# A change to a kernel

A Trainium2 kernel in raw Bass for eight cores. Each change is traced through the code before it is run; then its result is given, and at the end why.

## The inputs

From the reference program:

~~~python
D_MODEL = 2048
BATCH = 4
SEQ = 4096
DEPTH = 1
HEAD_DIM = 128
D_ATTN = D_MODEL // 2
N_ATTN_HEADS = D_ATTN // HEAD_DIM
D_GMLP = D_MODEL - D_ATTN
N_GMLP_HEADS = D_GMLP // HEAD_DIM
D_MIX = D_ATTN + D_GMLP
CHUNK = 128
Q_BLOCK = 128
D_FF = 4 * D_MODEL
EPS = 1e-6
def setup_inputs(seed: int = 0) -> dict:
    key = jax.random.key(seed)
    ks = jax.random.split(key, 20)
    L = DEPTH
    nrm = jax.random.normal
    x = nrm(ks[0], (BATCH, SEQ, D_MODEL), jnp.float32)
    norm_mix_g = 1.0 + 0.02 * nrm(ks[1], (L, D_MODEL), jnp.float32)
    w_qkv = nrm(ks[2], (L, D_MODEL, 3 * D_ATTN), jnp.float32) * D_MODEL ** -0.5
    w_f = nrm(ks[3], (L, D_MODEL, N_ATTN_HEADS), jnp.float32) * 0.1 * D_MODEL ** -0.5
    w_g = nrm(ks[4], (L, D_MODEL, 2 * D_GMLP), jnp.float32) * D_MODEL ** -0.5
    w_in = jnp.concatenate([w_qkv, w_f, w_g], axis=-1)
    b_f = jax.random.uniform(ks[5], (L, N_ATTN_HEADS), jnp.float32, 1.0, 5.0)
    gmlp_ln_g = 1.0 + 0.02 * nrm(ks[6], (L, D_GMLP), jnp.float32)
    gmlp_ln_b = 0.02 * nrm(ks[7], (L, D_GMLP), jnp.float32)
    w_s = nrm(ks[8], (L, N_GMLP_HEADS, CHUNK, CHUNK), jnp.float32) * CHUNK ** -0.5
    b_s = 1.0 + 0.1 * nrm(ks[9], (L, N_GMLP_HEADS, CHUNK), jnp.float32)
    attn_out_g = 1.0 + 0.02 * nrm(ks[10], (L, D_ATTN), jnp.float32)
    gmlp_out_g = 1.0 + 0.02 * nrm(ks[11], (L, D_GMLP), jnp.float32)
    w_out = nrm(ks[12], (L, D_MIX, D_MODEL), jnp.float32) * D_MIX ** -0.5
    norm_ffn_g = 1.0 + 0.02 * nrm(ks[13], (L, D_MODEL), jnp.float32)
    w_ff1 = nrm(ks[14], (L, D_MODEL, D_FF), jnp.float32) * D_MODEL ** -0.5
    w_ff2 = nrm(ks[15], (L, D_FF, D_MODEL), jnp.float32) * D_FF ** -0.5
    norm_final_g = 1.0 + 0.02 * nrm(ks[16], (D_MODEL,), jnp.float32)
    return {"x": x, "norm_mix_g": norm_mix_g, "w_in": w_in, "b_f": b_f,
            "gmlp_ln_g": gmlp_ln_g, "gmlp_ln_b": gmlp_ln_b, "w_s": w_s, "b_s": b_s,
            "attn_out_g": attn_out_g, "gmlp_out_g": gmlp_out_g, "w_out": w_out,
            "norm_ffn_g": norm_ffn_g, "w_ff1": w_ff1, "w_ff2": w_ff2,
            "norm_final_g": norm_final_g}
~~~

## The kernel

This version passes the check below. Parts that the changes do not touch are left out, as marked.

~~~python
import contextlib
import numpy as np
import concourse.bass as bass
import concourse.mybir as mybir
from concourse.bass_utils import run_bass_kernel_spmd
F32 = mybir.dt.float32
BF16 = mybir.dt.bfloat16
U8 = mybir.dt.uint8
I32 = mybir.dt.int32
AF = mybir.ActivationFunctionType
ALU = mybir.AluOpType
BIG = 30000.0
EPS = 1e-6
GELU = AF.Gelu_apprx_tanh
DM = 2048
NH = 8
DFF = 8192
NCH = 4
KC = DM // 128
DA = NH * 128
EC = 2 * NH
NOWN = NCH * 512
# ... lines 23 to 26 left out
NDG = DM // 512
NFG = DFF // 2048
# ... lines 29 to 32 left out
class Arena:
# ... lines 34 to 38 left out
        self.off = 0
        self.n = 0
    def alloc(self, name, shape, dtype):
        nb = (4 if dtype == F32 else 2) * int(np.prod(shape[1:]))
        off = (self.off + 31) // 32 * 32
        assert off + nb <= self.size, "SBUF arena overflow at %s: %d + %d > %d" % (name, off, nb, self.size)
        self.n += 1
        t = self.nc.alloc_sbuf_tensor_at("%s_%d" % (name, self.n), list(shape), dtype, offset=self.base + off)
        self.off = off + nb
        return t
class Chain:
    def __init__(self, e, sem):
        self.e, self.sem, self.n = e, sem, 0
    def did(self, ins):
        ins.then_inc(self.sem, 1)
        self.n += 1
    def settle(self):
        self.e.wait_ge(self.sem, self.n)
def build():
    nc = bass.Bass("TRN2", target_bir_lowering=False)
    def din(name, shape):
        return nc.dram_tensor(name, list(shape), F32, kind="ExternalInput").ap()
    x_own = din("x_own", [NOWN, DM])
# ... lines 62 to 69 left out
    gfin_d = din("gfin", [1, DM])
# ... lines 71 to 77 left out
    out_d = nc.dram_tensor("out", [NOWN, DM], F32, kind="ExternalOutput").ap()
    def dscr(name, shape):
        return nc.dram_tensor(name, list(shape), BF16, kind="Internal").ap()
# ... lines 81 to 83 left out
    MTs = dscr("MTs", [EC, 128, NOWN])
# ... lines 85 to 90 left out
    pieces = {}
    def mk_piece(name, src):
        pieces[name] = (dscr("wb_" + name, [128, 16, 512]), src.rearrange("(c p) n -> p c n", p=128))
    out_names = ["out%d" % d for d in range(NDG)]
    cast_order = list(out_names)
    for dg in range(NDG):
        mk_piece(out_names[dg], w_out[:, dg * 512:(dg + 1) * 512])
    for fg in range(NFG):
        for fq in range(4):
            c0 = fg * 2048 + fq * 512
            mk_piece("ff1_%d_%d" % (fg, fq), w_ff1[:, c0:c0 + 512])
            cast_order.append("ff1_%d_%d" % (fg, fq))
        for dg in range(NDG):
            mk_piece("ff2_%d_%d" % (fg, dg), w_ff2[fg * 2048:(fg + 1) * 2048, dg * 512:(dg + 1) * 512])
# ... lines 105 to 128 stand in the diff
    ones_f = A.alloc("ones_f", [128, 128], F32)
    ones_b = A.alloc("ones_b", [128, 128], BF16)
    tri_f = A.alloc("tri_f", [128, 128], F32)
    tri_b = A.alloc("tri_b", [128, 128], BF16)
    par = A.alloc("par", [128, 4], F32)
    g1col = A.alloc("g1col", [128, KC], F32)
    g2col = A.alloc("g2col", [128, KC], F32)
# ... lines 136 to 144 left out
    RR = A.alloc("RR", [128, 2, NOWN // 128], F32)
# ... lines 146 to 149 left out
    W = [A.alloc("W%d" % i, [128, KC, 512], BF16) for i in range(4)]
# ... lines 151 to 155 left out
    A.off = vst_off
# ... lines 157 to 160 left out
    A.off = ut_off
    wsTf = A.alloc("wsTf", [128, NH, 128], F32)
    A.off = ut_end
# ... lines 164 to 171 left out
    A.off = x_off
# ... lines 173 to 179 left out
    A.off = mark
# ... lines 181 to 188 left out
    gates_end = A.off
# ... lines 190 to 192 left out
    Dm = A.alloc("Dm", [128, 3, NOWN // 128, 128], BF16)
    Fqb = [A.alloc("Fqb%d" % i, [128, NOWN], F32) for i in range(2)]
    NSB = 4
    Tb = [A.alloc("Tb%d" % i, [128, 512], F32) for i in range(NSB)]
    Pb = [A.alloc("Pb%d" % i, [128, 512], BF16) for i in range(NSB)]
    Lc = [A.alloc("Lc%d" % i, [128, 512], F32) for i in range(2)]
# ... lines 199 to 213 stand in the diff
    ost = [A.alloc("ost%d" % i, [128, DM], F32) for i in range(2)]
    assert A.off <= end_off
    A.off = end_off
    rj_off = A.off
    junk2 = A.alloc("junk2", [128, DM], BF16)
# ... lines 219 to 224 stand in the diff
    PS_T, PS_R, PS_F, PS_SQ = (0, 1), (2, 3, 4, 5), 6, 0
    use_no = {}
    use_by = []
    use_cnt = []
    n_by = {"D": 0, "A": 0}
    def then_use(kind, t, pi, b):
        by = "D" if kind in "kq" else "A"
        n_by[by] += 1
        use_no[kind, t, pi, b] = len(use_by)
        use_by.append(by)
        use_cnt.append(n_by[by])
# ... lines 236 to 274 left out
    for qi in range(NCH):
        unit_end.append(8 * (qi + 1) + (unit_end[-1] if unit_end else 0))
    n_head = NI // NH
    masks_to = []
    for it in items:
        masks_to.append((masks_to[-1] if masks_to else 0) + (it[6] is not None))
    NU = NH * NCH
    def geom(it):
        h, qi, n, nkb, s, masked, dg = it
        c0 = 0 if dg is None else dg * 128
        return c0, 512 - c0, qi * 512 + c0
    with contextlib.ExitStack() as es:
        def sem(name):
            return es.enter_context(nc.semaphore(name))
# ... lines 289 to 295 stand in the diff
        s_hb = [[sem("head%d_%s" % (i, k)) for k in ("k", "v", "q")] for i in range(2)]
        s_ast = [sem("ast_out%d" % i) for i in range(2)]
        s_gfin, s_mT = sem("gfin"), sem("mT")
        s_x1 = [sem("x1_%d" % i) for i in range(2)]
        s_out = [sem("out%d" % i) for i in range(2)]
        s_pool0, s_cst = sem("pool_consts"), sem("dve_consts")
        s_mm, s_f, s_tr = sem("group_done"), sem("f_done"), sem("transposed")
        s_mix, s_ssq = sem("mixed"), sem("ssq_done")
        s_evD, s_evA, s_fe, s_hT = sem("emptied_dve"), sem("emptied_act"), sem("f_emptied"), sem("hT_ready")
        s_sq, s_xn, s_dv = sem("x_squared"), sem("x_normed"), sem("dve_chain")
        s_vln, s_t1, s_gm, s_sqb, s_mw, s_ssqe = sem("vln"), sem("t1"), sem("gm"), sem("gm_squared"), sem("mst_written"), sem("ssq_emptied")
        s_lfe, s_lfl, s_cum, s_FH = sem("gate_exp"), sem("gate_log"), sem("gate_cum"), sem("FH_ready")
        s_S, s_T, s_P, s_M, s_PV = sem("S"), sem("T"), sem("P"), sem("P_masked"), sem("PV")
        s_Dm, s_fqp, s_Fqb = sem("Dm"), sem("Fq_psum"), sem("Fqb")
        s_lnl = sem("ln_sums")
        s_lc, s_an, s_asq, s_astw, s_ssqa, s_ssqd = sem("Lc"), sem("an"), sem("asq"), sem("ast"), sem("ssqa"), sem("ssqa_added")
        s_RR = sem("RR")
        s_op, s_ope = sem("outproj"), sem("outproj_added")
        s_f1, s_relu, s_aT = sem("ff1"), sem("relu"), sem("aT")
        s_f2, s_f2e = sem("ff2"), sem("ff2_added")
        s_h2s, s_h2n, s_tr2, s_h2T = sem("x1_squared"), sem("x1_normed"), sem("x1_transposed"), sem("h2T")
        s_fs, s_fo = sem("final_squared"), sem("final_out")
        block = es.enter_context(nc.Block())
        s_done = {"op": s_op, "f1": s_f1, "f2": s_f2}
# ... lines 320 to 332 left out
        def attention_over(e):
            e.wait_ge(s_PV, NI)
            e.wait_ge(s_P, NI)
            e.wait_ge(s_lc, NU)
            e.wait_ge(s_ssqd, NU)
            e.wait_ge(s_RR, 1)
            e.wait_ge(s_ast[0], 16 * (NU // 2))
            e.wait_ge(s_ast[1], 16 * (NU // 2))
        @block.sync
        def _(e):
            for dst, src in ((par[:, 0:1], par_d[:]), (g1col[:], g1col_d[:]), (g2col[:], g2col_d[:]), (gacol[:], gacol_d[:]),
                             (ggcol[:], ggcol_d[:]), (bfb[:], bf_d[0:1, :].partition_broadcast(128)), (wsTf[:], wsT_d[:])):
                e.dma_start(out=dst, in_=src).then_inc(s_const, 16)
            for n in range(4 * NT):
                tt, b = ORDER[n // 4], n % 4
                src, r0 = (x_own, tt * 512) if tt < NCH else (x_ext, (tt - NCH) * 512)
                if n >= 2:
                    e.wait_ge(s_xn, n - 1)
                e.dma_start(out=xin[n % 2][:], in_=src[r0 + b * 128:r0 + (b + 1) * 128, :]).then_inc(s_x[n % 2], 16)
            e.wait_ge(s_xn, 4 * NT)
            e.wait_ge(s_tr, 8 * NT)
# ... lines 354 to 368 stand in the diff
                i = h % 2
                if h >= 2:
                    e.wait_ge(s_PV, (h - 1) * n_head)
# ... lines 372 to 398 stand in the diff
        @block.tensor
# ... lines 400 to 409 stand in the diff
            def x_transpose(oi, b, half):
                n = 8 * oi + 2 * b + half
                e.wait_ge(s_xn, 4 * oi + b + 1)
                if n >= 2:
                    e.wait_ge(s_hT, n - 1)
                for c in range(8):
                    k = half * 8 + c
                    ins = e.transpose(out=psb(PS_T[half])[:, c * 128:(c + 1) * 128], in_=xnb[b][:, k * 128:(k + 1) * 128], identity=ident_b[:])
                ins.then_inc(s_tr, 1)
            def by_feature(kind, t, pi, j, hTt):
# ... lines 420 to 423 left out
                for c in range(KC):
                    ins = e.matmul(ps[PS_R[n % 4]][:], lhsT=W[w_slot[name]][:, c, j * 128:(j + 1) * 128], rhs=hTt[:, c, :], start=(c == 0), stop=(c == KC - 1))
                ins.then_inc(s_mm, 1)
            def by_token(kind, t, pi, b, hTt):
# ... lines 428 to 431 left out
                for c in range(KC):
                    ins = e.matmul(ps[PS_R[n % 4]][:], lhsT=hTt[:, c, b * 128:(b + 1) * 128], rhs=W[w_slot[name]][:, c, :], start=(c == 0), stop=(c == KC - 1))
                ins.then_inc(s_mm, 1)
            def mix(g):
                e.wait_ge(s_vln, g + 1)
                for hh in range(2):
# ... lines 438 to 440 left out
                    for j in range(4):
                        h = hh * 4 + j
                        ins = e.matmul(ps[bank][:, j * 128:(j + 1) * 128], lhsT=vln[g % 2][:, h * 128:(h + 1) * 128], rhs=wsT[:, h, :], start=True, stop=True)
                    ins.then_inc(s_mix, 1)
            def gm_squares(g):
                e.wait_ge(s_sqb, 2 * g + 2)
                for h in range(NH):
                    ins = e.matmul(ps[PS_SQ][:, g:g + 1], lhsT=sqb[:, g % 2, h, :], rhs=ones_b[:, 0:1], start=(h == 0), stop=(h == NH - 1))
                ins.then_inc(s_ssq, 1)
# ... lines 450 to 452 left out
            for oi in range(NT):
# ... lines 454 to 465 left out
                for b in range(4):
                    for c in range(KC):
                        ins = e.matmul(ps[PS_F][:, b * NH:(b + 1) * NH], lhsT=hTt[:, c, b * 128:(b + 1) * 128], rhs=Wf[:, c, :],
                                       start=(c == 0), stop=(c == KC - 1))
                ins.then_inc(s_f, 1)
# ... lines 471 to 494 left out
            e.matmul(ps[0][:, 0:NBLK * NH], lhsT=tri_f[:], rhs=LF[:].rearrange("p s h -> p (s h)"), start=True, stop=True).then_inc(s_cum, 1)
            e.matmul(ps[1][:, 0:NBLK * NH], lhsT=ones_f[:], rhs=LF[:].rearrange("p s h -> p (s h)"), start=True, stop=True).then_inc(s_cum, 1)
            def Fq_chunk(h, qc, bank):
# ... lines 498 to 500 left out
                for x in range(3):
                    ins = e.matmul(ps[bank][:], lhsT=ones_b[:], rhs=Dm[:, x, qc * 4:(qc + 1) * 4, :].rearrange("p b t -> p (b t)"),
                                   start=(x == 0), stop=(x == 2))
                ins.then_inc(s_fqp, 1)
            def S(g):
                h, qi, n, nkb, s, masked, dg = items[g]
# ... lines 507 to 514 left out
            def attn_squares(u):
                e.wait_ge(s_asq, u + 1)
                la = PS_O[u % 2][1]
                for b in range(4):
                    ins = e.matmul(ps[la][:, b:b + 1], lhsT=asq[u % 2][:, b * 128:(b + 1) * 128], rhs=ones_b[:, 0:1], start=True, stop=True)
                ins.then_inc(s_ssqa, 1)
# ... lines 521 to 525 left out
            for g, (h, qi, n, nkb, s, masked, dg) in enumerate(items):
# ... lines 527 to 546 left out
                if dg is not None:
# ... lines 548 to 551 left out
                e.matmul(ps[oa][:, c0:c0 + N], lhsT=Vh[h % 2][:, s, :], rhs=pb[:, 0:N], start=(n == 0), stop=(n == nkb - 1))
                e.matmul(ps[la][:, c0:c0 + N], lhsT=ones_b[:], rhs=pb[:, 0:N], start=(n == 0), stop=(n == nkb - 1)).then_inc(s_PV, 1)
            attn_squares(NU - 1)
            def outproj(tt):
                e.wait_ge(s_mT, 16 * (tt + 1))
                if tt == 0:
# ... lines 558 to 586 stand in the diff
                    e.wait_ge(s_ope, 16 * (tt + 1))
                for fq in range(4):
                    slot = piece()
                    for j in range(4):
                        n = (tt * NFG + fg) * 16 + fq * 4 + j
                        if n >= 4:
                            e.wait_ge(s_relu, n - 3)
                        for c in range(KC):
                            ins = e.matmul(ps[n % 4][:], lhsT=slot[:, c, j * 128:(j + 1) * 128], rhs=h2T[:, c, :], start=(c == 0), stop=(c == KC - 1))
# ... lines 596 to 612 stand in the diff
                    if fg + 1 < NFG:
                        ff1(tt, fg + 1)
# ... lines 615 to 622 stand in the diff
                n = 4 * oi + b
                e.wait_ge(s_x[n % 2], 16 * (n // 2 + 1))
                if n >= 1:
                    e.wait_ge(s_sq, n)
                e.activation(out=junk[:], in_=xin[n % 2][:], func=AF.Square, accum_out=st4[:, b:b + 1]).then_inc(s_sq, 1)
            n_kst = [0]
# ... lines 629 to 633 left out
            def from_bank(kind, t, pi, b, out, func):
                n = use_no[kind, t, pi, b]
                e.wait_ge(s_mm, n + 1)
                e.activation(out=out, in_=ps[PS_R[n % 4]][:], func=func).then_inc(s_evA, 1)
            def gm_square(g):
                if g >= 2:
                    e.wait_ge(s_ssq, g - 1)
                for hh in range(2):
                    e.wait_ge(s_gm, 2 * g + hh + 1)
                    e.activation(out=sqb[:, g % 2, hh * 4:(hh + 1) * 4, :], in_=t1[hh][:], func=AF.Square).then_inc(s_sqb, 1)
# ... lines 644 to 666 left out
            def gm_store(t):
                e.wait_ge(s_mw, 8 * (t + 1))
                e.dma_start(out=MTs[NH:2 * NH, :, t * 512:(t + 1) * 512].rearrange("h p t -> p h t"), in_=mst[:]).then_inc(s_mst, 16)
# ... lines 670 to 694 left out
            def Fq_copy(h, qc, bank):
                e.wait_ge(s_fqp, NQC * h + qc + 1)
                e.activation(out=Fqb[h % 2][:, qc * 512:(qc + 1) * 512], in_=ps[bank][:], func=AF.Copy).then_inc(s_Fqb, 1)
            def unit_sums(u):
# ... lines 699 to 701 left out
                e.activation(out=Lc[u % 2][:], in_=ps[PS_O[u % 2][1]][:], func=AF.Ln).then_inc(s_lnl, 1)
# ... lines 703 to 714 left out
                e.activation(out=Pb[g % NSB][:, 0:N], in_=Tb[g % NSB][:, 0:N], func=AF.Exp, bias=bias, scale=1.0).then_inc(s_P, 1)
                if u >= 1 and n == 1:
                    unit_sums(u - 1)
                if qi == 1 and 4 <= n < 4 + NQC and h + 1 < NH:
                    Fq_copy(h + 1, n - 4, PS_O[(u + 1) % 2][1])
            unit_sums(NU - 1)
# ... lines 721 to 727 stand in the diff
                        e.wait_ge(s_fs, 4 * (tt - 1))
                    if b >= 1:
                        e.wait_ge(s_h2s, 4 * tt + b)
                    e.activation(out=junk2[:], in_=x1b[tt % 2][:, b, :], func=AF.Square, accum_out=st8[:, b:b + 1]).then_inc(s_h2s, 1)
            def relu(tt, fg):
                if fg == 0:
                    e.wait_ge(s_h2s, 4 * (tt + 1))
# ... lines 735 to 763 stand in the diff
            def rsqrt(dst, src, n, last):
                ta, tb = rsA[:, 0:n], rsB[:, 0:n]
                own.did(e.tensor_single_scalar(out=ta.bitcast(I32), in_=src.bitcast(I32), scalar=1, op=ALU.arith_shift_right))
                own.settle()
                own.did(e.tensor_scalar(out=dst.bitcast(I32), in0=ta.bitcast(I32), scalar1=-1.0, scalar2=float(0x5f3759df), op0=ALU.mult, op1=ALU.add))
                own.settle()
                for i in range(3):
                    own.did(e.tensor_tensor(out=tb, in0=dst, in1=dst, op=ALU.mult))
                    own.settle()
                    own.did(e.tensor_tensor(out=tb, in0=tb, in1=src, op=ALU.mult))
                    own.settle()
                    own.did(e.tensor_scalar(out=tb, in0=tb, scalar1=-0.5, scalar2=1.5, op0=ALU.mult, op1=ALU.add))
                    own.settle()
                    ins = e.tensor_tensor(out=dst, in0=dst, in1=tb, op=ALU.mult)
                    if i == 2 and last is not None:
                        ins.then_inc(last, 1)
                    else:
                        own.did(ins)
                        own.settle()
            def x_norm(oi, b):
# ... lines 784 to 790 left out
                e.tensor_scalar(out=xnb[b][:], in0=xin[n % 2][:], scalar1=st4[:, 4 + b:5 + b], scalar2=None, op0=ALU.mult).then_inc(s_xn, 1)
            def hT_from_psum(oi):
                for b in range(4):
                    for half in range(2):
                        e.wait_ge(s_tr, 8 * oi + 2 * b + half + 1)
                        e.tensor_tensor(out=hT[oi % 4][:, half * 8:half * 8 + 8, b * 128:(b + 1) * 128],
                                        in0=psb(PS_T[half])[:, 0:1024].rearrange("p (c t) -> p c t", c=8),
                                        in1=g1col[:, half * 8:half * 8 + 8].unsqueeze(2).to_broadcast([128, 8, 128]), op=ALU.mult).then_inc(s_hT, 1)
            n_kst = [0]
            def to_kst(kind, t, pi, j):
# ... lines 801 to 806 left out
                e.tensor_copy(out=kst[k % 2][:, j, :], in_=ps[PS_R[n % 4]][:]).then_inc(s_evD, 1)
            e.wait_ge(s_pool0, 4)
            e.tensor_copy(out=ident_b[:], in_=ident_f[:]).then_inc(s_cst, 1)
# ... lines 810 to 813 left out
            e.tensor_scalar(out=par[:, 1:2], in0=par[:, 0:1], scalar1=-1.0, scalar2=1.0, op0=ALU.mult, op1=ALU.add).then_inc(s_cst, 1)
            e.tensor_scalar(out=par[:, 2:3], in0=par[:, 0:1], scalar1=-1.0, scalar2=BIG, op0=ALU.add, op1=ALU.mult).then_inc(s_cst, 1)
            e.tensor_tensor(out=wsT[:], in0=wsTf[:], in1=tri_f[:].unsqueeze(1).to_broadcast([128, NH, 128]), op=ALU.mult).then_inc(s_cst, 1)
# ... lines 817 to 820 left out
            for oi, tt in enumerate(ORDER):
# ... lines 822 to 829 left out
                e.tensor_tensor(out=LF[:, tt * 4:(tt + 1) * 4, :], in0=ps[PS_F][:, 0:4 * NH].rearrange("p (b h) -> p b h", b=4),
                                in1=bfb[:].unsqueeze(1).to_broadcast([128, 4, NH]), op=ALU.add).then_inc(s_fe, 1)
# ... lines 832 to 925 left out
            def T(g):
                h, qi, n, nkb, s, masked, dg = items[g]
# ... lines 928 to 933 left out
                e.scalar_tensor_tensor(out=Tb[g % NSB][:, 0:N], in0=ps[PS_S[g % NSB]][:, 0:N], scalar=SCALE, in1=Fqb[h % 2][:, q0:q0 + N],
                                       op0=ALU.mult, op1=ALU.add).then_inc(s_T, 1)
            def unit_out(u):
# ... lines 937 to 940 left out
                e.tensor_tensor(out=an[u % 2][:], in0=ps[oa][:], in1=Lc[u % 2][:], op=ALU.mult).then_inc(s_an, 1)
# ... lines 942 to 945 left out
                e.tensor_tensor(out=SSQ[:, 0, qi * 4:(qi + 1) * 4], in0=SSQ[:, 0, qi * 4:(qi + 1) * 4], in1=ps[la][:, 0:4], op=ALU.add).then_inc(s_ssqd, 1)
            T(0)
            T(1)
            for g, (h, qi, n, nkb, s, masked, dg) in enumerate(items):
# ... lines 950 to 952 left out
                if dg is not None:
                    e.wait_ge(s_P, g + 1)
                    pb = Pb[g % NSB]
                    e.tensor_tensor(out=pb[:, 0:128], in0=pb[:, 0:128], in1=tri_b[:], op=ALU.mult).then_inc(s_M, 1)
# ... lines 957 to 960 left out
            e.wait_ge(s_ssqe, 1)
            own.did(e.tensor_scalar(out=RR0[:], in0=SSQ[:], scalar1=1.0 / DA, scalar2=EPS, op0=ALU.mult, op1=ALU.add))
            own.settle()
            rsqrt(RR[:].rearrange("p a b -> p (a b)"), RR0[:].rearrange("p a b -> p (a b)"), 2 * (NOWN // 128), s_RR)
            attention_over(e)
# ... lines 966 to 998 stand in the diff
                        e.wait_ge(s_out[i], 16 * 2 * tt)
                if fg >= 2:
# ... lines 1001 to 1032 stand in the diff
                    if fg + 1 < NFG:
# ... lines 1034 to 1044 stand in the diff
            own.did(e.memset(ones_f[:], 1.0))
            own.did(e.memset(ident_f[:], 1.0))
            own.settle()
            own.did(e.affine_select(out=ident_f[:], in_=ident_f[:], pattern=[[-1, 128]], compare_op=ALU.is_equal, fill=0.0, base=0, channel_multiplier=1))
            own.did(e.affine_select(out=tri_f[:], in_=ones_f[:], pattern=[[1, 128]], compare_op=ALU.is_ge, fill=0.0, base=0, channel_multiplier=-1))
            def load_w(name):
# ... lines 1051 to 1054 left out
            def cast(count, after, every):
                for i in range(count):
# ... lines 1057 to 1059 left out
                    e.dma_start(out=pieces[name][0][:], in_=pieces[name][1]).then_inc(s_cast[name], 16)
# ... lines 1061 to 1073 left out
            def gate_diagonals(h):
                if h >= 1:
                    e.wait_ge(s_fqp, NQC * h)
                for x in range(3):
                    e.tensor_tensor(out=Dm[:, x], in0=ident_b[:].unsqueeze(1).to_broadcast([128, NOWN // 128, 128]),
                                    in1=FH[:, x, :, h:h + 1].to_broadcast([128, NOWN // 128, 128]), op=ALU.mult).then_inc(s_Dm, 1)
            def unit_store(u):
# ... lines 1081 to 1085 left out
                e.tensor_tensor(out=asq[u % 2][:], in0=an[u % 2][:], in1=an[u % 2][:], op=ALU.mult).then_inc(s_asq, 1)
                e.tensor_scalar(out=ast[u % 2][:], in0=an[u % 2][:], scalar1=gacol[:, h:h + 1], scalar2=1.0, op0=ALU.mult, op1=ALU.mult).then_inc(s_astw, 1)
                e.wait_ge(s_astw, u + 1)
                e.dma_start(out=MTs[h, :, qi * 512:(qi + 1) * 512], in_=ast[u % 2][:]).then_inc(s_ast[u % 2], 16)
# ... lines 1090 to 1139 left out
~~~

## The check

Each version is built for the chip and then run in the instruction-level simulator with its race detector on. The run must end, and the outputs must be finite and agree with the reference within bounds. A version can fail by a data race, a semaphore race, a deadlock, NaN or inf, wrong values, a read of memory that it has not written, or a refusal by the build. The simulator fills memory that was never written with NaN and refuses most reads of bytes that still belong to an earlier tile.

## Change 1, to the kernel above

~~~diff
--- before.py
+++ after.py
@@ -105,24 +105,40 @@
             cast_order.append("ff2_%d_%d" % (fg, dg))
     ring_order = []
     done = {"op": 0, "f1": 0, "f2": 0}
-    def then_piece(name, by, groups):
-        done[by] += groups
-        ring_order.append((name, by, done[by]))
-    def out_pieces():
-        for name in out_names:
-            then_piece(name, "op", 4)
-    out_pieces()
+    n_slot = [0] * 5
+    n_ring = [0]
+    def then_piece(name, by, upto, slot=None):
+        if slot is None:
+            slot = n_ring[0] % 3
+            n_ring[0] += 1
+        n_slot[slot] += 1
+        ring_order.append((name, slot, n_slot[slot], by, upto))
+    def pieces_in_turn(names, by):
+        for name in names:
+            done[by] += 4
+            then_piece(name, by, done[by])
+    def pieces_at_once(names, by, at, slot):
+        for i, name in enumerate(names):
+            then_piece(name, by, done[by] + 13 + i, slot if i == at else None)
+        done[by] += 16
+    pieces_at_once(out_names, "op", 3, 3)
     for tt in range(NCH):
-        for fq in range(4):
-            then_piece("ff1_0_%d" % fq, "f1", 4)
+        pieces_in_turn(["ff1_0_%d" % fq for fq in range(4)], "f1")
         for fg in range(NFG):
             if fg + 1 < NFG:
-                for fq in range(4):
-                    then_piece("ff1_%d_%d" % (fg + 1, fq), "f1", 4)
+                pieces_in_turn(["ff1_%d_%d" % (fg + 1, fq) for fq in range(4)], "f1")
             if fg == NFG - 1 and tt + 1 < NCH:
-                out_pieces()
-            for dg in range(NDG):
-                then_piece("ff2_%d_%d" % (fg, dg), "f2", 4)
+                pieces_in_turn(out_names, "op")
+            if fg == NFG - 1 and tt == NCH - 1:
+                pieces_at_once(["ff2_%d_%d" % (fg, dg) for dg in range(NDG)], "f2", 2, 4)
+            else:
+                pieces_in_turn(["ff2_%d_%d" % (fg, dg) for dg in range(NDG)], "f2")
+    def out_stage(tt, b):
+        return (ost_last if tt == NCH - 1 else ost)[b % 2]
+    def by_block(at_once):
+        return [(dg, b) for b in range(4) for dg in range(NDG)] if at_once else [(dg, b) for dg in range(NDG) for b in range(4)]
+    op_order = [by_block(tt == 0) for tt in range(NCH)]
+    f2_order = [[by_block(tt == NCH - 1 and fg == NFG - 1) for fg in range(NFG)] for tt in range(NCH)]
     A = Arena(nc, 207 * 1024)
     ident_f = A.alloc("ident_f", [128, 128], F32)
     ident_b = A.alloc("ident_b", [128, 128], BF16)
@@ -199,15 +215,19 @@
     an = [A.alloc("an%d" % i, [128, 512], F32) for i in range(2)]
     asq = [A.alloc("asq%d" % i, [128, 512], BF16) for i in range(2)]
     ast = [A.alloc("ast%d" % i, [128, 512], BF16) for i in range(2)]
+    attn_end = A.off
     A.off = mark
-    wring = [A.alloc("wring%d" % i, [128, 16, 512], BF16) for i in range(3)]
-    gfin_b = A.alloc("gfin_b", [128, DM], F32)
+    x1_1_off = A.off
+    wring3 = A.alloc("wring3", [128, 16, 512], BF16)
+    A.off = x1_1_off
+    x1_1 = A.alloc("x1_1", [128, 4, DM], F32)
+    h2T = A.alloc("h2T", [128, KC, 512], BF16)
     mT = A.alloc("mT", [128, EC, 512], BF16)
-    x1b = [A.alloc("x1_%d" % i, [128, 4, DM], F32) for i in range(2)]
-    h2T = A.alloc("h2T", [128, KC, 512], BF16)
     at_off = A.off
     aT = [A.alloc("aT%d" % i, [128, 16, 512], BF16) for i in range(2)]
     end_off = A.off
+    A.off = at_off
+    ost_last = [A.alloc("ost_last%d" % i, [128, DM], F32) for i in range(2)]
     A.off = at_off
     xnb2 = [A.alloc("xnb2_%d" % i, [128, DM], BF16) for i in range(4)]
     A.off = at_off + 16 * 512 * 2
@@ -219,6 +239,14 @@
     A.off = rj_off
     rtmp = [A.alloc("rtmp%d" % i, [128, 512], F32) for i in range(2)]
     st8 = A.alloc("st8", [128, 16], F32)
+    assert A.off >= attn_end
+    x1_0_off = A.off
+    wring4 = A.alloc("wring4", [128, 16, 512], BF16)
+    A.off = x1_0_off
+    x1_0 = A.alloc("x1_0", [128, 4, DM], F32)
+    x1b = [x1_0, x1_1]
+    gfin_b = A.alloc("gfin_b", [128, DM], F32)
+    wring = [A.alloc("wring%d" % i, [128, 16, 512], BF16) for i in range(3)] + [wring3, wring4]
     ps = [nc.alloc_psum_tensor("ps%d" % i, [128, 512], F32) for i in range(8)]
     def psb(i):
         return ps[i][:].bitcast(BF16)
@@ -289,7 +317,7 @@
         s_cast = {name: sem("cast_" + name) for name in cast_order}
         s_const, s_gconst = sem("consts"), sem("gmlp_consts")
         s_w = {name: sem("w_" + name) for name in list(w_slot) + ["f"]}
-        s_ring = [sem("ring%d" % i) for i in range(3)]
+        s_ring = [sem("ring%d" % i) for i in range(5)]
         s_x = [sem("xin%d" % i) for i in range(2)]
         s_kst = [sem("kst%d" % i) for i in range(2)]
         s_vst, s_mst = sem("vst"), sem("mst")
@@ -354,15 +382,19 @@
             for dst, src in ((lng_b[:], lng_d[0:1, :].partition_broadcast(128)), (lnb_b[:], lnb_d[0:1, :].partition_broadcast(128)),
                              (bsb[:].rearrange("p h t -> p (h t)"), bs_d[0:1, :].partition_broadcast(128))):
                 e.dma_start(out=dst, in_=src).then_inc(s_gconst, 16)
-            ring = [0]
+            ring, last = [0], {}
             def fill_ring(upto):
                 while ring[0] < min(upto, len(ring_order)):
-                    k = ring[0]
-                    name = ring_order[k][0]
+                    name, slot, n, by, until = ring_order[ring[0]]
                     e.wait_ge(s_cast[name], 16)
-                    if k >= 3:
-                        e.wait_ge(s_done[ring_order[k - 3][1]], ring_order[k - 3][2])
-                    e.dma_start(out=wring[k % 3][:], in_=pieces[name][0][:]).then_inc(s_ring[k % 3], 16)
+                    if slot in last:
+                        e.wait_ge(s_done[last[slot][0]], last[slot][1])
+                    elif slot == 3:
+                        attention_over(e)
+                    elif slot == 4:
+                        e.wait_ge(s_fo, 4 * (NCH - 1))
+                    e.dma_start(out=wring[slot][:], in_=pieces[name][0][:]).then_inc(s_ring[slot], 16)
+                    last[slot] = (by, until)
                     ring[0] += 1
             projections_over(e)
             def load_head(h):
@@ -372,27 +404,33 @@
                 e.dma_start(out=KTh[i][:], in_=KTs[h, :, :]).then_inc(s_hb[i][0], 16)
                 e.dma_start(out=Vh[i][:], in_=Vs[:, h * 128:(h + 1) * 128].rearrange("(s p) d -> p s d", p=128)).then_inc(s_hb[i][1], 16)
                 e.dma_start(out=QTh[i][:], in_=QTs[h, :, :]).then_inc(s_hb[i][2], 16)
-            for h in range(NH):
+            def load_merged(tt):
+                if tt >= 1:
+                    e.wait_ge(s_op, 16 * tt)
+                e.dma_start(out=mT[:], in_=MTs[:, :, tt * 512:(tt + 1) * 512].rearrange("c p t -> p c t")).then_inc(s_mT, 16)
+            def load_x1(tt):
+                if tt == 1:
+                    e.wait_ge(s_op, 16)
+                if tt >= 2:
+                    e.wait_ge(s_fo, 4 * (tt - 1))
+                e.dma_start(out=x1b[tt % 2][:], in_=x_own[tt * 512:(tt + 1) * 512, :].rearrange("(b p) d -> p b d", p=128)).then_inc(s_x1[tt % 2], 16)
+            load_head(0)
+            load_head(1)
+            load_x1(0)
+            e.dma_start(out=gfin_b[:], in_=gfin_d[0:1, :].partition_broadcast(128)).then_inc(s_gfin, 16)
+            fill_ring(3)
+            for h in range(2, NH):
                 load_head(h)
             attention_over(e)
-            e.dma_start(out=gfin_b[:], in_=gfin_d[0:1, :].partition_broadcast(128)).then_inc(s_gfin, 16)
-            def load_inputs(tt):
-                if tt >= 1:
-                    e.wait_ge(s_op, NDG * 4 * tt)
-                if tt >= 2:
-                    e.wait_ge(s_fo, 4 * (tt - 1))
-                e.dma_start(out=mT[:], in_=MTs[:, :, tt * 512:(tt + 1) * 512].rearrange("c p t -> p c t")).then_inc(s_mT, 16)
-                e.dma_start(out=x1b[tt % 2][:], in_=x_own[tt * 512:(tt + 1) * 512, :].rearrange("(b p) d -> p b d", p=128)).then_inc(s_x1[tt % 2], 16)
-            load_inputs(0)
-            pos = 0
-            fill_ring(pos + 6)
-            pos += 4
+            load_merged(0)
+            pos = 4
             for tt in range(NCH):
                 if tt + 1 < NCH:
-                    load_inputs(tt + 1)
-                per = 8 * NFG + (4 if tt + 1 < NCH else 0)
-                pos += per
-                fill_ring(pos + 2)
+                    fill_ring(pos + 12)
+                    load_merged(tt + 1)
+                    fill_ring(pos + 16)
+                    load_x1(tt + 1)
+                pos += 8 * NFG + (4 if tt + 1 < NCH else 0)
             fill_ring(len(ring_order))
             for i in range(2):
                 e.wait_ge(s_out[i], 16 * (2 * NCH))
@@ -400,10 +438,10 @@
         def _(e):
             ring = [0]
             def piece():
-                k = ring[0]
+                name, slot, n, by, until = ring_order[ring[0]]
                 ring[0] += 1
-                e.wait_ge(s_ring[k % 3], 16 * (k // 3 + 1))
-                return wring[k % 3]
+                e.wait_ge(s_ring[slot], 16 * n)
+                return wring[slot]
             def bank_free(n):
                 if n >= 4:
                     e.wait_ge(s_evD if use_by[n - 4] == "D" else s_evA, use_cnt[n - 4])
@@ -558,29 +596,31 @@
                     e.wait_ge(s_ssqd, NU)
                 else:
                     e.wait_ge(s_relu, 64 * tt)
-                for dg in range(NDG):
-                    slot = piece()
-                    for b in range(4):
-                        n = (tt * NDG + dg) * 4 + b
-                        pa, pg = 2 * (n % 2), 2 * (n % 2) + 1
-                        if n >= 2:
-                            e.wait_ge(s_ope, n - 1)
-                        for c in range(NH):
-                            e.matmul(ps[pa][:], lhsT=mT[:, c, b * 128:(b + 1) * 128], rhs=slot[:, c, 0:512], start=(c == 0), stop=(c == NH - 1))
-                        for c in range(NH):
-                            ins = e.matmul(ps[pg][:], lhsT=mT[:, NH + c, b * 128:(b + 1) * 128], rhs=slot[:, NH + c, 0:512], start=(c == 0), stop=(c == NH - 1))
-                        ins.then_inc(s_op, 1)
-            def x1_transposes(tt):
-                for b in range(4):
-                    e.wait_ge(s_h2n, 4 * tt + b + 1)
-                    for half in range(2):
-                        n = 8 * tt + 2 * b + half
-                        if n >= 2:
-                            e.wait_ge(s_h2T, n - 1)
-                        for c in range(8):
-                            k = half * 8 + c
-                            ins = e.transpose(out=psb(4 + half)[:, c * 128:(c + 1) * 128], in_=xnb2[b][:, k * 128:(k + 1) * 128], identity=ident_b[:])
-                        ins.then_inc(s_tr2, 1)
+                slot = {}
+                for i, (dg, b) in enumerate(op_order[tt]):
+                    n = 16 * tt + i
+                    pa, pg = 2 * (n % 2), 2 * (n % 2) + 1
+                    if dg not in slot:
+                        slot[dg] = piece()
+                    if n >= 2:
+                        e.wait_ge(s_ope, n - 1)
+                    for c in range(NH):
+                        e.matmul(ps[pa][:], lhsT=mT[:, c, b * 128:(b + 1) * 128], rhs=slot[dg][:, c, 0:512], start=(c == 0), stop=(c == NH - 1))
+                    for c in range(NH):
+                        ins = e.matmul(ps[pg][:], lhsT=mT[:, NH + c, b * 128:(b + 1) * 128], rhs=slot[dg][:, NH + c, 0:512], start=(c == 0), stop=(c == NH - 1))
+                    ins.then_inc(s_op, 1)
+                    if tt == 0 and dg == NDG - 1 and b >= 1:
+                        x1_transpose(0, b - 1, 0)
+                        x1_transpose(0, b - 1, 1)
+            def x1_transpose(tt, b, half):
+                n = 8 * tt + 2 * b + half
+                e.wait_ge(s_h2n, 4 * tt + b + 1)
+                if n >= 2:
+                    e.wait_ge(s_h2T, n - 1)
+                for c in range(8):
+                    k = half * 8 + c
+                    ins = e.transpose(out=psb(4 + half)[:, c * 128:(c + 1) * 128], in_=xnb2[b][:, k * 128:(k + 1) * 128], identity=ident_b[:])
+                ins.then_inc(s_tr2, 1)
             def ff1(tt, fg):
                 if fg == 0:
                     e.wait_ge(s_h2T, 8 * (tt + 1))
@@ -596,17 +636,21 @@
                         ins.then_inc(s_f1, 1)
             def ff2(tt, fg):
                 e.wait_ge(s_aT, (tt * NFG + fg + 1) * 16)
-                for dg in range(NDG):
-                    slot = piece()
-                    for b in range(4):
-                        n = (tt * NFG + fg) * 16 + dg * 4 + b
-                        if n >= 2:
-                            e.wait_ge(s_f2e, n - 1)
-                        for c in range(16):
-                            ins = e.matmul(ps[6 + n % 2][:], lhsT=aT[fg % 2][:, c, b * 128:(b + 1) * 128], rhs=slot[:, c, 0:512], start=(c == 0), stop=(c == 15))
-                        ins.then_inc(s_f2, 1)
+                slot = {}
+                for i, (dg, b) in enumerate(f2_order[tt][fg]):
+                    n = (tt * NFG + fg) * 16 + i
+                    if dg not in slot:
+                        slot[dg] = piece()
+                    if n >= 2:
+                        e.wait_ge(s_f2e, n - 1)
+                    for c in range(16):
+                        ins = e.matmul(ps[6 + n % 2][:], lhsT=aT[fg % 2][:, c, b * 128:(b + 1) * 128], rhs=slot[dg][:, c, 0:512], start=(c == 0), stop=(c == 15))
+                    ins.then_inc(s_f2, 1)
+                    if fg == NFG - 1 and tt + 1 < NCH and 4 <= i < 12:
+                        x1_transpose(tt + 1, (i - 4) // 2, (i - 4) % 2)
             outproj(0)
-            x1_transposes(0)
+            x1_transpose(0, 3, 0)
+            x1_transpose(0, 3, 1)
             for tt in range(NCH):
                 ff1(tt, 0)
                 for fg in range(NFG):
@@ -615,8 +659,6 @@
                     if fg == NFG - 1 and tt + 1 < NCH:
                         outproj(tt + 1)
                     ff2(tt, fg)
-                if tt + 1 < NCH:
-                    x1_transposes(tt + 1)
         @block.scalar
         def _(e):
             def x_square(oi, b):
@@ -721,7 +763,7 @@
             attention_over(e)
             def x1_square(tt):
                 for b in range(4):
-                    e.wait_ge(s_ope, 16 * tt + 12 + b + 1)
+                    e.wait_ge(s_ope, 16 * tt + op_order[tt].index((NDG - 1, b)) + 1)
                     if tt >= 1:
                         e.wait_ge(s_aT, 64 * tt)
                     if tt >= 2:
@@ -735,29 +777,36 @@
                     if tt >= 1:
                         e.wait_ge(s_fs, 4 * tt)
                 for i in range(16):
+                    if tt >= 1 and fg == 0 and 1 <= i <= 4:
+                        out_store(tt - 1, i - 1)
                     n = (tt * NFG + fg) * 16 + i
                     e.wait_ge(s_f1, n + 1)
                     if n >= 2:
                         e.wait_ge(s_aT, n - 1)
                     e.activation(out=rtmp[n % 2][:], in_=ps[n % 4][:], func=AF.Relu).then_inc(s_relu, 1)
-            def final(tt):
-                for b in range(4):
-                    e.wait_ge(s_f2e, 64 * tt + 60 + b + 1)
-                    if b >= 1:
-                        e.wait_ge(s_fs, 4 * tt + b)
-                    elif tt + 1 < NCH:
-                        e.wait_ge(s_h2s, 4 * tt + 8)
-                    e.activation(out=junk2[:], in_=x1b[tt % 2][:, b, :], func=AF.Square, accum_out=st8[:, 8 + b:9 + b]).then_inc(s_fs, 1)
-                    e.wait_ge(s_fo, 4 * tt + b + 1)
-                    r0 = tt * 512 + b * 128
-                    e.dma_start(out=out_d[r0:r0 + 128, :], in_=ost[b % 2][:]).then_inc(s_out[b % 2], 16)
+            def final_square(tt, b):
+                e.wait_ge(s_f2e, 64 * tt + 48 + f2_order[tt][NFG - 1].index((NDG - 1, b)) + 1)
+                if b >= 1:
+                    e.wait_ge(s_fs, 4 * tt + b)
+                elif tt + 1 < NCH:
+                    e.wait_ge(s_h2s, 4 * tt + 8)
+                else:
+                    e.wait_ge(s_aT, 64 * NCH)
+                e.activation(out=junk2[:], in_=x1b[tt % 2][:, b, :], func=AF.Square, accum_out=st8[:, 8 + b:9 + b]).then_inc(s_fs, 1)
+            def out_store(tt, b):
+                e.wait_ge(s_fo, 4 * tt + b + 1)
+                r0 = tt * 512 + b * 128
+                e.dma_start(out=out_d[r0:r0 + 128, :], in_=out_stage(tt, b)[:]).then_inc(s_out[b % 2], 16)
             x1_square(0)
             for tt in range(NCH):
                 for fg in range(NFG):
                     relu(tt, fg)
                 if tt + 1 < NCH:
                     x1_square(tt + 1)
-                final(tt)
+                for b in range(4):
+                    final_square(tt, b)
+                    if tt == NCH - 1:
+                        out_store(tt, b)
         @block.vector
         def _(e):
             own = Chain(e, s_dv)
@@ -966,33 +1015,36 @@
             def outproj_add(tt):
                 x1 = x1b[tt % 2]
                 e.wait_ge(s_x1[tt % 2], 16 * (tt // 2 + 1))
-                for dg in range(NDG):
-                    for b in range(4):
-                        n = (tt * NDG + dg) * 4 + b
-                        pa, pg = 2 * (n % 2), 2 * (n % 2) + 1
-                        bi = tt * 4 + b
-                        xs = x1[:, b, dg * 512:(dg + 1) * 512]
-                        e.wait_ge(s_op, n + 1)
-                        own.did(e.scalar_tensor_tensor(out=xs, in0=ps[pa][:], scalar=RR[:, 0, bi:bi + 1], in1=xs, op0=ALU.mult, op1=ALU.add))
-                        own.settle()
-                        e.scalar_tensor_tensor(out=xs, in0=ps[pg][:], scalar=RR[:, 1, bi:bi + 1], in1=xs, op0=ALU.mult, op1=ALU.add).then_inc(s_ope, 1)
-            def x1_norm(tt):
-                x1 = x1b[tt % 2]
-                if tt >= 1:
+                for i, (dg, b) in enumerate(op_order[tt]):
+                    n = 16 * tt + i
+                    pa, pg = 2 * (n % 2), 2 * (n % 2) + 1
+                    bi = tt * 4 + b
+                    xs = x1[:, b, dg * 512:(dg + 1) * 512]
+                    e.wait_ge(s_op, n + 1)
+                    own.did(e.scalar_tensor_tensor(out=xs, in0=ps[pa][:], scalar=RR[:, 0, bi:bi + 1], in1=xs, op0=ALU.mult, op1=ALU.add))
+                    own.settle()
+                    e.scalar_tensor_tensor(out=xs, in0=ps[pg][:], scalar=RR[:, 1, bi:bi + 1], in1=xs, op0=ALU.mult, op1=ALU.add).then_inc(s_ope, 1)
+                    if tt == 0 and b >= 1:
+                        if dg == 0:
+                            x1_scale(0, b - 1, 1)
+                        if dg == 1:
+                            x1_norm(0, b - 1)
+                        if b >= 2 and dg >= 2:
+                            h2T_from_psum(0, b - 2, dg - 2)
+            def x1_scale(tt, b, n):
+                e.wait_ge(s_h2s, 4 * tt + b + n)
+                own.did(e.tensor_scalar(out=st8[:, b:b + n], in0=st8[:, b:b + n], scalar1=1.0 / DM, scalar2=EPS, op0=ALU.mult, op1=ALU.add))
+                own.settle()
+                rsqrt(st8[:, 4 + b:4 + b + n], st8[:, b:b + n], n, None)
+            def x1_norm(tt, b):
+                if b == 0 and tt >= 1:
                     e.wait_ge(s_f2, (tt * NFG - 1) * 16)
-                for b in range(4):
-                    e.wait_ge(s_h2s, 4 * tt + b + 1)
-                    own.did(e.tensor_scalar(out=st8[:, b:b + 1], in0=st8[:, b:b + 1], scalar1=1.0 / DM, scalar2=EPS, op0=ALU.mult, op1=ALU.add))
-                    own.settle()
-                    rsqrt(st8[:, 4 + b:5 + b], st8[:, b:b + 1], 1, None)
-                    e.tensor_scalar(out=xnb2[b][:], in0=x1[:, b, :], scalar1=st8[:, 4 + b:5 + b], scalar2=None, op0=ALU.mult).then_inc(s_h2n, 1)
-            def h2T_from_psum(tt):
-                for b in range(4):
-                    for half in range(2):
-                        e.wait_ge(s_tr2, 8 * tt + 2 * b + half + 1)
-                        e.tensor_tensor(out=h2T[:, half * 8:half * 8 + 8, b * 128:(b + 1) * 128],
-                                        in0=psb(4 + half)[:, 0:1024].rearrange("p (c t) -> p c t", c=8),
-                                        in1=g2col[:, half * 8:half * 8 + 8].unsqueeze(2).to_broadcast([128, 8, 128]), op=ALU.mult).then_inc(s_h2T, 1)
+                e.tensor_scalar(out=xnb2[b][:], in0=x1b[tt % 2][:, b, :], scalar1=st8[:, 4 + b:5 + b], scalar2=None, op0=ALU.mult).then_inc(s_h2n, 1)
+            def h2T_from_psum(tt, b, half):
+                e.wait_ge(s_tr2, 8 * tt + 2 * b + half + 1)
+                e.tensor_tensor(out=h2T[:, half * 8:half * 8 + 8, b * 128:(b + 1) * 128],
+                                in0=psb(4 + half)[:, 0:1024].rearrange("p (c t) -> p c t", c=8),
+                                in1=g2col[:, half * 8:half * 8 + 8].unsqueeze(2).to_broadcast([128, 8, 128]), op=ALU.mult).then_inc(s_h2T, 1)
             def square(tt, fg):
                 if fg == 1 and tt >= 1:
                     for i in range(2):
@@ -1001,32 +1053,49 @@
                     e.wait_ge(s_f2, (tt * NFG + fg - 1) * 16)
                 for i in range(16):
                     n = (tt * NFG + fg) * 16 + i
+                    if tt >= 1 and fg == 0 and i < 4:
+                        final_out(tt - 1, i)
                     e.wait_ge(s_relu, n + 1)
                     e.tensor_tensor(out=aT[fg % 2][:, i, :], in0=rtmp[n % 2][:], in1=rtmp[n % 2][:], op=ALU.mult).then_inc(s_aT, 1)
             def ff2_add(tt, fg):
                 x1 = x1b[tt % 2]
-                for dg in range(NDG):
-                    for b in range(4):
-                        n = (tt * NFG + fg) * 16 + dg * 4 + b
-                        xs = x1[:, b, dg * 512:(dg + 1) * 512]
-                        e.wait_ge(s_f2, n + 1)
-                        e.tensor_tensor(out=xs, in0=ps[6 + n % 2][:], in1=xs, op=ALU.add).then_inc(s_f2e, 1)
-            def final(tt):
-                x1 = x1b[tt % 2]
-                for b in range(4):
-                    n = 4 * tt + b
-                    e.wait_ge(s_fs, n + 1)
-                    own.did(e.tensor_scalar(out=st8[:, 8 + b:9 + b], in0=st8[:, 8 + b:9 + b], scalar1=1.0 / DM, scalar2=EPS, op0=ALU.mult, op1=ALU.add))
-                    own.settle()
-                    rsqrt(st8[:, 12 + b:13 + b], st8[:, 8 + b:9 + b], 1, None)
-                    if b >= 2:
-                        e.wait_ge(s_out[b % 2], 16 * (2 * tt + 1))
-                    e.scalar_tensor_tensor(out=ost[b % 2][:], in0=x1[:, b, :], scalar=st8[:, 12 + b:13 + b], in1=gfin_b[:], op0=ALU.mult,
-                                           op1=ALU.mult).then_inc(s_fo, 1)
+                for i, (dg, b) in enumerate(f2_order[tt][fg]):
+                    n = (tt * NFG + fg) * 16 + i
+                    xs = x1[:, b, dg * 512:(dg + 1) * 512]
+                    e.wait_ge(s_f2, n + 1)
+                    e.tensor_tensor(out=xs, in0=ps[6 + n % 2][:], in1=xs, op=ALU.add).then_inc(s_f2e, 1)
+                    if fg == NFG - 1 and tt + 1 < NCH:
+                        if i == 0:
+                            x1_scale(tt + 1, 0, 4)
+                        elif i < 5:
+                            x1_norm(tt + 1, i - 1)
+                        elif i < 13:
+                            h2T_from_psum(tt + 1, (i - 5) // 2, (i - 5) % 2)
+                    if fg == NFG - 1 and tt == NCH - 1 and b >= 1:
+                        if dg == 0:
+                            final_scale(tt, b - 1, 1)
+                        elif dg == 1:
+                            final_out(tt, b - 1)
+            def final_scale(tt, b, n):
+                e.wait_ge(s_fs, 4 * tt + b + n)
+                own.did(e.tensor_scalar(out=st8[:, 8 + b:8 + b + n], in0=st8[:, 8 + b:8 + b + n], scalar1=1.0 / DM, scalar2=EPS, op0=ALU.mult, op1=ALU.add))
+                own.settle()
+                rsqrt(st8[:, 12 + b:12 + b + n], st8[:, 8 + b:8 + b + n], n, None)
+            def final_out(tt, b):
+                if b == 0 and tt + 1 < NCH:
+                    e.wait_ge(s_f2, 64 * (tt + 1))
+                if b >= 2:
+                    e.wait_ge(s_out[b % 2], 16 * (2 * tt + 1))
+                e.scalar_tensor_tensor(out=out_stage(tt, b)[:], in0=x1b[tt % 2][:, b, :], scalar=st8[:, 12 + b:13 + b], in1=gfin_b[:], op0=ALU.mult,
+                                       op1=ALU.mult).then_inc(s_fo, 1)
             e.wait_ge(s_gfin, 16)
             outproj_add(0)
-            x1_norm(0)
-            h2T_from_psum(0)
+            for half in range(2):
+                h2T_from_psum(0, 2, half)
+            x1_scale(0, 3, 1)
+            x1_norm(0, 3)
+            for half in range(2):
+                h2T_from_psum(0, 3, half)
             for tt in range(NCH):
                 square(tt, 0)
                 for fg in range(NFG):
@@ -1034,11 +1103,11 @@
                         square(tt, fg + 1)
                     if fg == NFG - 1 and tt + 1 < NCH:
                         outproj_add(tt + 1)
-                        x1_norm(tt + 1)
                     ff2_add(tt, fg)
                 if tt + 1 < NCH:
-                    h2T_from_psum(tt + 1)
-                final(tt)
+                    final_scale(tt, 0, 4)
+            final_scale(NCH - 1, 3, 1)
+            final_out(NCH - 1, 3)
         @block.gpsimd
         def _(e):
             own = Chain(e, s_pool0)
~~~

### Trace

1. Hunks in order.
 - Ring plan: five slots, `n_slot`, `pieces_at_once`, `op_order`, `f2_order`, `out_stage`.
 - Arena: `x1_1` at `mark`, `wring3` aliased onto it; `ost_last` aliased onto `aT[0]`; `x1_0`, `gfin_b` and `wring0..2` after `st8`; `wring4` aliased onto `x1_0`.
 - `s_ring` grows to five.
 - Sync: early `load_x1(0)`, gfin and `fill_ring(3)`; `load_merged` and `load_x1` are split.
 - PE: `outproj` and `ff2` follow the order lists, with `x1_transpose` woven in (banks 4 and 5).
 - ACT: `x1_square` index, `final_square`, `out_store` inside `relu`.
 - DVE: `x1_scale`, `x1_norm`, `h2T_from_psum` and `final_out` woven into the adds and `square`.

2. Space. From `mark`, the old bytes were 49152 + 8192 + 16384 + 65536 + 16384 + 32768 + 4160 = 192576. The new bytes are 32768 + 16384 + 16384 + 32768 + 4160 + 32768 + 8192 + 49152 = 192576, the same. `assert A.off >= attn_end` requires attention to end within 102464 bytes of `mark`. The printed part from `Dm` to `ast` is 12288 + 16384 + 8192 + 4096 + 4096 + 4096 + 2048 + 2048 = 53248. The head buffers and the gates are left out, so this total cannot be formed.

3. Does PE consume pieces in ring order? `out0..2` take slots 0, 1, 2 and `out3` takes slot 3. The block order meets dg 0..3 within b=0, so `piece()` is called in that order. For piece i the last use is (i, 3), index 12+i, count 13+i, which is `done[by] + 13 + i`. The following `ff1_0_*` take slots 0, 1, 2, 0. In the last ff2, three pieces use three successive ring slots and dg=2 uses slot 4, so all four are live in distinct buffers. `e.wait_ge(s_ring[slot], 16 * n)` uses the per-slot number, and each refill waits on the former user's count, so no slot has two DMAs in flight.

4. Aliases. `wring3` covers attention memory, and its first fill calls `attention_over(e)`. `x1_1` is loaded after `if tt == 1: e.wait_ge(s_op, 16)`, when all readers of `wring3` are done. `wring4` waits `s_fo >= 12`, the end of `final_out(2, 3)`; `x1_0` holds tt=2 and is not used by tt=3. `load_x1(2)` waits `s_fo >= 4` and `load_x1(3)` waits 8, the previous tenant's finals in both cases.

5. Are the early writes safe? `x1_0`, `gfin_b` and `wring0..2` lie above `attn_end` by the assert, and are written after `projections_over(e)`. The body of that function is left out, so which projection buffers it covers is not visible. `fill_ring(3)` also waits for `s_cast` before head 2 is loaded. The pacing in `cast` is left out; the out pieces stand first in `cast_order`, and heads 0 and 1 are already issued. Nothing printed shows a cycle.

6. Can sync stall on its own order? At tt=0, `fill_ring(16)` reaches `ff2_0_3`, then `load_merged(1)` waits `s_op` 16. `outproj(1)` uses pieces 32..35, so both precede its need. At tt=1 pos is 40: fill to 52, merged waits `s_op` 32, fill to 56, then `load_x1(2)` waits `s_fo` 4. Those finals happen in `square(1, 0)`, which needs pieces 40..43 only. At tt=2 pos is 76 and the shape repeats with `s_fo` 8. The tail's slot 4 needs `s_fo` 12 from `square(3, 0)`, long before the last ff2.

7. Woven `outproj(0)`. PE after i=7 (b=1, dg=3) transposes block 0 and waits `s_h2n` 1. DVE gives that at i=5; `x1_scale(0, 0, 1)` at i=4 waits `s_h2s` 1, for which ACT needs `s_ope` 4, already given. PE after i=11 transposes n=2, 3 and waits `s_h2T` 1, 2; DVE gives them at i=10, 11, needing `s_op` 11, 12 and `s_tr2` 1, 2, all earlier. After i=15, n=4, 5 wait 3, 4, given at DVE i=14, 15. The tail gives n=6, 7 after `h2T_from_psum(0, 2, half)`, with norm 3 in between: PE needs `s_h2T` 5, 6 and `s_h2n` 4, none of which needs n=6. No cycle.

8. Woven `ff2(0, 3)`. DVE: i=0 scales, i=1..4 norms blocks 0..3, i=5..12 copies h2T. PE i=4..11 transposes. PE i=6 (n=10) waits `s_h2n` 6 (DVE i=2) and `s_h2T` 9 (DVE i=5). DVE i=5 waits `s_tr2` 9, from PE i=4. PE i=11 (n=15) waits `s_h2T` 14, DVE i=10, which needs PE's transpose at i=9. The loop closes in order.

9. Is `h2T` overwritten while ff1 reads it? `square(0, 3)` has already waited `s_relu` 64, which follows every ff1 group of tt=0. `xnb2` lies on `aT[0]`: `e.wait_ge(s_f2, (tt * NFG - 1) * 16)` is 48 for tt=1, the end of ff2(0, 2), while ff2(0, 3) reads `aT[1]`. `square(1, 0)` rewrites `aT[0]` after DVE waited on all `s_tr2`. Banks 4 and 5 are apart from 6, 7 and 0..3.

10. `ost` lies on `aT[1]`. `final_out(tt - 1, 0)` waits `s_f2` 64·tt, and `square(tt, 1)` waits `s_out` 32·tt before writing `aT[1]`. DVE i=2 needs store 0, which ACT issues before its relu i=1 once `s_fo` has the first final, from DVE i=0. Store 1 is issued at ACT i=2, DVE i=3 needs it. No cycle.

11. Last tile. `final_out(3, 0)` has no explicit wait for `aT[0]` (`ost_last`). Its ff2_add at i=5 waited `s_f2` past 240, so ff2(3, 2)'s reads are over; the Trainium skill's TensorE page says matmuls start and complete in program order. For b=2, `s_out` 112 is six earlier stores plus store (3, 0). ACT: `final_square(3, 0)` needs `s_f2e` 244, then `out_store(3, 0)` needs `s_fo` 13 from DVE i=5. The next square needs 248, and DVE i=8 scales on `s_fs` 14. Order holds.

12. Scratch. `junk2` shares bytes with `rtmp`. `x1_square(tt)` waits `s_aT` 64·tt; `final_square` waits `s_h2s` 4tt+8, or `s_aT` 256 at the end; `relu(tt, 0)` waits `s_fs` 4tt. Each holder is released first. `st8` goes as ranges 0..3, 4..7, 8..11, 12..15; n=4 scales wait for all four accumulations, `own.settle()` stands between dependent steps, and `rsqrt`'s scratch already took width 32.

13. A same-engine read after write on `x1`: the last ff2 changes order. Chunk (3, 0) was n=44 of that tile and is now n=51; PE's n=51 waited `s_f2e` 50, so DVE's `s_f2` 52 covers it. Chunk (3, 1) goes 45 to 55, also covered.

14. Weighing: the printed waits close each reuse and each handshake. The riskiest access is the early write to `x1_0` and `wring0..2` during attention, closed by `assert A.off >= attn_end` and by `projections_over(e)`, whose body is not seen. The pacing of the casts and the assert's sum are the other unseen points. The forecast is a pass.

Verdict before the run: it passes the check (chance of passing: 80 in 100).

### Result

The version passed the check. It also gave the right result on a Trainium2 chip.

## Why change 1 passed

A near version deadlocked:

~~~text
DeadlockException: Deadlock detected!
simulate(): machine quiescent with 5 timeline(s) still parked — deadlock:
  Core 0: PE waits for SP, SP waits for PE.
  Core 0: PE is stuck at I-6826 (EventSemaphore, just before kernel.py:551): head0_k (Sem160) is 16 and must be >= 32. SP I-274 (DMACopy, kernel.py:404) would add 16, but comes 12 instructions after I-262, where SP is stuck; 2 more instructions would add to it.
  Core 0: SP is stuck at I-262 (EventSemaphore, just after kernel.py:396): PV (Sem202) is 157 and must be >= 640. PE I-6832 (Matmult, kernel.py:591) would add 1, but comes 6 instructions after I-6826, where PE is stuck; 482 more instructions would add to it.
[cut]
~~~

From that version to this one:

~~~diff
--- before.py
+++ after.py
@@ -386,5 +386,5 @@
             def fill_ring(upto):
                 while ring[0] < min(upto, len(ring_order)):
-                    name, slot, n, by, upto = ring_order[ring[0]]
+                    name, slot, n, by, until = ring_order[ring[0]]
                     e.wait_ge(s_cast[name], 16)
                     if slot in last:
@@ -395,5 +395,5 @@
                         e.wait_ge(s_fo, 4 * (NCH - 1))
                     e.dma_start(out=wring[slot][:], in_=pieces[name][0][:]).then_inc(s_ring[slot], 16)
-                    last[slot] = (by, upto)
+                    last[slot] = (by, until)
                     ring[0] += 1
             projections_over(e)
@@ -439,5 +439,5 @@
             ring = [0]
             def piece():
-                name, slot, n, by, upto = ring_order[ring[0]]
+                name, slot, n, by, until = ring_order[ring[0]]
                 ring[0] += 1
                 e.wait_ge(s_ring[slot], 16 * n)
~~~

The fragile place is the early `fill_ring(3)`, which sync now issues after `load_head(1)` and before `load_head(2)`. It must stop after the three `out` pieces for slots 0 to 2, because the fourth takes slot 3, and its first fill runs `attention_over(e)`, which waits for the whole of attention.

The bound is kept by `name, slot, n, by, until = ring_order[ring[0]]`: the unpacking leaves the parameter `upto` alone, so `min(upto, len(ring_order))` stays 3.

The near version unpacked into `upto`. After `out0`, the bound became that piece's own count, `done[by] + 13 + i`, so 13. The loop went on through `out1` and `out2` to `out3` and entered `e.wait_ge(s_PV, NI)`.

The message shows that wait: SP needs PV at 640 and finds 157. With 640 over eight heads, a head is 80 items, so PE has nearly finished heads 0 and 1. PE waits for `head0_k` at 32, the second load into that buffer, head 2's; that DMA comes 12 instructions later on SP.

The rule comes from the code (a Python parameter rebound inside its own loop) and from sync's program order as the message shows it.

The trace in hindsight. The forecast was right. 

The trace did not test the line on which the near version fell. Step 5 came nearest: it took `fill_ring(3)` as issuing three pieces and looked for a cycle only through `s_cast`. It never asked whether the loop's bound survives the unpacking. Step 6's stops at 16, 52 and 56 rest on the same bound.

Steps 7, 8, 10 and 11 recount correctly and close the woven handshakes.

Steps 2 and 5 rested on left-out lines: the attention sum, the body of `projections_over(e)` and the cast pacing. The build settles the assert; the simulator pass and the right result on the chip leave no failure from the other two in these runs.

To carry over. When a prefetch is moved ahead of loads that its own later entries wait on, check that its bound stops it in time, including that no unpacking inside the loop rebinds the bound's name.
